# Activation-engine start of the PEER slot loop, and its ordering against the stores of the overlapped input projection

A Trainium2 kernel in raw Bass, reviewed for correctness before it was run.

## The reference

~~~python
import math, functools
import jax, jax.numpy as jnp
from jax import lax
import numpy as np
D_MODEL = 1024
BATCH = 1
SEQ = 1024
DEPTH = 1
DEC_BATCH = 8
DEC_SEQ = 8
PAST_LEN = 512
PAGE_SIZE = 128
DA_HEADS = 4
DA_HD = 64
DA_VD = 2 * DA_HD
DA_WIDTH = DA_HEADS * DA_VD
DA_QK = DA_HEADS * 2 * DA_HD
RW_HEADS = 8
RW_HD = 64
RW_WIDTH = RW_HEADS * RW_HD
RW_W_RANK = 64
RW_A_RANK = 64
RW_G_RANK = 128
RW_PROJ = 3 * RW_WIDTH + RW_W_RANK + RW_A_RANK + RW_G_RANK
RW_GN_EPS = 64e-5
MIX_WIDTH = DA_WIDTH + RW_WIDTH
IN_PROJ = 2 * DA_QK + DA_WIDTH + RW_PROJ
PEER_HEADS = 8
PEER_NKEYS = 128
PEER_EXPERTS = PEER_NKEYS * PEER_NKEYS
PEER_KD = 128
PEER_TOPK = 16
PEER_CHUNK = 128
ROPE_THETA = 10000.0
Q_BLOCK = 128
NORM_EPS = 1e-6
NEG_INF = -1e30
kernel_name = 'hybrid_diffattn_rwkv7_peer_step'
def rms_norm(x, g):
    xf = x.astype(jnp.float32)
    y = xf * lax.rsqrt(jnp.mean(xf * xf, axis=-1, keepdims=True) + NORM_EPS)
    return (y * g.astype(jnp.float32)).astype(x.dtype)
def rope(x, pos):
    half = DA_HD // 2
    inv = ROPE_THETA ** (-jnp.arange(half, dtype=jnp.float32) / half)
    ang = pos.astype(jnp.float32)[:, None] * inv[None, :]
    cos = jnp.cos(ang)[None, :, None, None, :]
    sin = jnp.sin(ang)[None, :, None, None, :]
    xf = x.astype(jnp.float32)
    x1, x2 = xf[..., :half], xf[..., half:]
    return jnp.concatenate([x1 * cos - x2 * sin, x1 * sin + x2 * cos], axis=-1).astype(x.dtype)
def diff_attend(q, k, v, q_pos, k_pos, lam):
    s = jnp.einsum('bqhcd,bkhcd->bhcqk', q.astype(jnp.float32), k.astype(jnp.float32)) * (DA_HD ** -0.5)
    mask = k_pos[None, :] <= q_pos[:, None]
    p = jax.nn.softmax(jnp.where(mask, s, NEG_INF), axis=-1)
    a = p[:, :, 0] - lam * p[:, :, 1]
    return jnp.einsum('bhqk,bkhe->bqhe', a, v.astype(jnp.float32))
def attend_prompt(q, k, v, lam, pos):
    B, T = q.shape[0], q.shape[1]
    nb = T // Q_BLOCK
    qb = jnp.moveaxis(q.reshape(B, nb, Q_BLOCK, DA_HEADS, 2, DA_HD), 1, 0)
    pb = pos.reshape(nb, Q_BLOCK)
    ob = lax.map(lambda a: diff_attend(a[0], k, v, a[1], pos, lam), (qb, pb))
    return jnp.moveaxis(ob, 0, 1).reshape(B, T, DA_HEADS, DA_VD)
def attend_sample(q, k, v, lam, pos, k_cache, v_cache, page_table):
    Bd, T = q.shape[0], q.shape[1]
    past = page_table.shape[1] * PAGE_SIZE
    kp = k_cache[page_table].reshape(Bd, past, DA_HEADS, 2, DA_HD)
    vp = v_cache[page_table].reshape(Bd, past, DA_HEADS, DA_VD)
    k_all = jnp.concatenate([kp, k.astype(kp.dtype)], axis=1)
    v_all = jnp.concatenate([vp, v.astype(vp.dtype)], axis=1)
    k_pos = jnp.arange(past + T, dtype=jnp.int32)
    return diff_attend(q, k_all, v_all, pos, k_pos, lam)
def rwkv_time_mix(p, shift0, S0, mu, w0, w_up, a0, a_up, g_up, k_k, k_a, r_k, ln_w, ln_b):
    B, T, _ = p.shape
    W = RW_WIDTH
    p_prev = jnp.concatenate([shift0[:, None].astype(p.dtype), p[:, :-1]], axis=1)
    ps = p + (p_prev - p) * mu
    r, k, v = ps[..., :W], ps[..., W:2 * W], ps[..., 2 * W:3 * W]
    o = 3 * W
    xw = ps[..., o:o + RW_W_RANK]
    o += RW_W_RANK
    xa = ps[..., o:o + RW_A_RANK]
    o += RW_A_RANK
    xg = ps[..., o:o + RW_G_RANK]
    w = -jax.nn.softplus(-(w0 + jnp.tanh(xw) @ w_up)) - 0.5
    decay = jnp.exp(-jnp.exp(w.astype(jnp.float32)))
    a = jax.nn.sigmoid(a0 + xa @ a_up)
    g = jax.nn.sigmoid(xg) @ g_up
    heads = lambda t: t.reshape(B, T, RW_HEADS, RW_HD).astype(jnp.float32)
    r, k, v, a, decay = heads(r), heads(k), heads(v), heads(a), heads(decay)
    kk = k * k_k.reshape(RW_HEADS, RW_HD).astype(jnp.float32)
    kk = kk / jnp.maximum(jnp.sqrt(jnp.sum(kk * kk, axis=-1, keepdims=True)), 1e-12)
    k = k * (1.0 + (a - 1.0) * k_a.reshape(RW_HEADS, RW_HD).astype(jnp.float32))
    def step(S, inp):
        r_t, w_t, k_t, v_t, kk_t, b_t = inp
        sa = jnp.einsum('bhij,bhj->bhi', S, -kk_t)
        S = S * w_t[:, :, None, :] + sa[..., None] * b_t[:, :, None, :] + v_t[..., None] * k_t[:, :, None, :]
        return S, jnp.einsum('bhij,bhj->bhi', S, r_t)
    tm = lambda t: jnp.moveaxis(t, 1, 0)
    S, y = lax.scan(step, S0.astype(jnp.float32), (tm(r), tm(decay), tm(k), tm(v), tm(kk), tm(kk * a)))
    y = jnp.moveaxis(y, 0, 1)
    mean = jnp.mean(y, axis=-1, keepdims=True)
    var = jnp.mean(jnp.square(y - mean), axis=-1, keepdims=True)
    y = ((y - mean) * lax.rsqrt(var + RW_GN_EPS)).reshape(B, T, W)
    y = y * ln_w.astype(jnp.float32) + ln_b.astype(jnp.float32)
    bonus = jnp.sum(r * k * r_k.astype(jnp.float32), axis=-1, keepdims=True) * v
    y = (y + bonus.reshape(B, T, W)) * g.astype(jnp.float32)
    return y.astype(p.dtype), S, p[:, -1]
def peer_ffn(h, wq, sub_keys, u_tab, v_tab):
    B, T, D = h.shape
    n = B * T
    xt = h.reshape(n, D)
    n_pad = (-n) % PEER_CHUNK
    xc = jnp.pad(xt, ((0, n_pad), (0, 0))).reshape(-1, PEER_CHUNK, D)
    def chunk(xb):
        q = (xb @ wq).reshape(PEER_CHUNK, PEER_HEADS, 2, PEER_KD)
        s = jnp.einsum('thcd,hcnd->thcn', q.astype(jnp.float32), sub_keys.astype(jnp.float32))
        sv, si = lax.top_k(s, PEER_TOPK)
        cand = (sv[:, :, 0, :, None] + sv[:, :, 1, None, :]).reshape(PEER_CHUNK, PEER_HEADS, -1)
        cidx = (si[:, :, 0, :, None] * PEER_NKEYS + si[:, :, 1, None, :]).reshape(PEER_CHUNK, PEER_HEADS, -1)
        bv, bi = lax.top_k(cand, PEER_TOPK)
        eidx = jnp.take_along_axis(cidx, bi, axis=-1)
        gate = jax.nn.softmax(bv, axis=-1)
        u = u_tab[eidx]
        v = v_tab[eidx]
        act = jax.nn.gelu(jnp.einsum('thkd,td->thk', u, xb))
        return jnp.einsum('thk,thkd->td', (gate * act.astype(jnp.float32)).astype(xb.dtype), v)
    out = lax.map(chunk, xc).reshape(-1, D)[:n]
    return out.reshape(B, T, D)
def trunk_layer(x, pos, attend, wkv0, shift0, lam, lam_init, attn_norm, w_in, w_out, da_subln,
                rw_mu, rw_w0, rw_w_up, rw_a0, rw_a_up, rw_g_up, rw_k_k, rw_k_a, rw_r_k, rw_ln_w, rw_ln_b,
                ffn_norm, peer_wq, peer_sub_keys, peer_u, peer_v):
    B, T, _ = x.shape
    xn = rms_norm(x, attn_norm)
    proj = xn @ w_in
    q = rope(proj[..., :DA_QK].reshape(B, T, DA_HEADS, 2, DA_HD), pos)
    k = rope(proj[..., DA_QK:2 * DA_QK].reshape(B, T, DA_HEADS, 2, DA_HD), pos)
    v = proj[..., 2 * DA_QK:2 * DA_QK + DA_WIDTH].reshape(B, T, DA_HEADS, DA_VD)
    p_rw = proj[..., 2 * DA_QK + DA_WIDTH:]
    o_da = attend(q, k, v, lam)
    o_da = rms_norm(o_da, da_subln) * (1.0 - lam_init)
    o_rw, wkv, shift = rwkv_time_mix(p_rw, shift0, wkv0, rw_mu, rw_w0, rw_w_up, rw_a0, rw_a_up, rw_g_up,
                                     rw_k_k, rw_k_a, rw_r_k, rw_ln_w, rw_ln_b)
    mixed = jnp.concatenate([o_da.reshape(B, T, DA_WIDTH).astype(x.dtype), o_rw], axis=-1)
    h = x + mixed @ w_out
    h = h + peer_ffn(rms_norm(h, ffn_norm), peer_wq, peer_sub_keys, peer_u, peer_v)
    return h, k.reshape(B, T, DA_HEADS, 2 * DA_HD), v, wkv, shift
def setup_inputs(seed: int = 0) -> dict:
    key = jax.random.key(seed)
    ks = jax.random.split(key, 40)
    f32 = jnp.float32
    nrm = lambda kk, shape, s: jax.random.normal(kk, shape, f32) * s
    n_pages = PAST_LEN // PAGE_SIZE
    n_used = DEC_BATCH * n_pages
    n_pool = n_used + max(1, n_used // 4)
    page_table = jax.random.permutation(ks[0], n_pool)[:n_used].reshape(DEC_BATCH, n_pages).astype(jnp.int32)
    L = DEPTH
    return {
        'x_prompt': nrm(ks[1], (BATCH, SEQ, D_MODEL), 1.0),
        'x_sample': nrm(ks[2], (DEC_BATCH, DEC_SEQ, D_MODEL), 1.0),
        'cache_k': nrm(ks[3], (L, n_pool, PAGE_SIZE, DA_HEADS, 2 * DA_HD), 1.0),
        'cache_v': nrm(ks[4], (L, n_pool, PAGE_SIZE, DA_HEADS, DA_VD), 1.0),
        'state_wkv': nrm(ks[5], (L, DEC_BATCH, RW_HEADS, RW_HD, RW_HD), 0.5),
        'state_shift': nrm(ks[6], (L, DEC_BATCH, RW_PROJ), 1.0),
        'page_table': page_table,
        'attn_norm': 1.0 + nrm(ks[7], (L, D_MODEL), 0.01),
        'w_in': nrm(ks[8], (L, D_MODEL, IN_PROJ), D_MODEL ** -0.5),
        'w_out': nrm(ks[9], (L, MIX_WIDTH, D_MODEL), MIX_WIDTH ** -0.5),
        'da_lambda_q1': nrm(ks[10], (L, DA_HD), 0.1),
        'da_lambda_k1': nrm(ks[11], (L, DA_HD), 0.1),
        'da_lambda_q2': nrm(ks[12], (L, DA_HD), 0.1),
        'da_lambda_k2': nrm(ks[13], (L, DA_HD), 0.1),
        'da_subln': 1.0 + nrm(ks[14], (L, DA_VD), 0.01),
        'rw_mu': jax.random.uniform(ks[15], (L, RW_PROJ), f32, 0.0, 1.0),
        'rw_w0': jax.random.uniform(ks[16], (L, RW_WIDTH), f32, -6.0, 0.0),
        'rw_w_up': nrm(ks[17], (L, RW_W_RANK, RW_WIDTH), 0.5 * RW_W_RANK ** -0.5),
        'rw_a0': nrm(ks[18], (L, RW_WIDTH), 0.5),
        'rw_a_up': nrm(ks[19], (L, RW_A_RANK, RW_WIDTH), 0.5 * RW_A_RANK ** -0.5),
        'rw_g_up': nrm(ks[20], (L, RW_G_RANK, RW_WIDTH), RW_G_RANK ** -0.5),
        'rw_k_k': 0.85 + nrm(ks[21], (L, RW_WIDTH), 0.05),
        'rw_k_a': 1.0 + nrm(ks[22], (L, RW_WIDTH), 0.05),
        'rw_r_k': nrm(ks[23], (L, RW_HEADS, RW_HD), 0.1),
        'rw_ln_w': 1.0 + nrm(ks[24], (L, RW_WIDTH), 0.01),
        'rw_ln_b': nrm(ks[25], (L, RW_WIDTH), 0.01),
        'ffn_norm': 1.0 + nrm(ks[26], (L, D_MODEL), 0.01),
        'peer_wq': nrm(ks[27], (L, D_MODEL, PEER_HEADS * 2 * PEER_KD), D_MODEL ** -0.5),
        'peer_sub_keys': nrm(ks[28], (L, PEER_HEADS, 2, PEER_NKEYS, PEER_KD), PEER_KD ** -0.5),
        'peer_u': nrm(ks[29], (L, PEER_EXPERTS, D_MODEL), D_MODEL ** -0.5),
        'peer_v': nrm(ks[30], (L, PEER_EXPERTS, D_MODEL), PEER_HEADS ** -0.5),
        'final_norm': 1.0 + nrm(ks[31], (D_MODEL,), 0.01),
    }
def reference(x_prompt, x_sample, cache_k, cache_v, state_wkv, state_shift, page_table,
              attn_norm, w_in, w_out, da_lambda_q1, da_lambda_k1, da_lambda_q2, da_lambda_k2, da_subln,
              rw_mu, rw_w0, rw_w_up, rw_a0, rw_a_up, rw_g_up, rw_k_k, rw_k_a, rw_r_k, rw_ln_w, rw_ln_b,
              ffn_norm, peer_wq, peer_sub_keys, peer_u, peer_v, final_norm):
    B, T_p = x_prompt.shape[0], x_prompt.shape[1]
    T_s = x_sample.shape[1]
    past = page_table.shape[1] * PAGE_SIZE
    pos_p = jnp.arange(T_p, dtype=jnp.int32)
    pos_s = past + jnp.arange(T_s, dtype=jnp.int32)
    yp, ys = x_prompt, x_sample
    kp_l, vp_l, wp_l, sp_l, ks_l, vs_l, ws_l, ss_l = [], [], [], [], [], [], [], []
    for l in range(DEPTH):
        lam_init = 0.8 - 0.6 * math.exp(-0.3 * l)
        f = lambda t: t.astype(jnp.float32)
        lam = (jnp.exp(jnp.sum(f(da_lambda_q1[l]) * f(da_lambda_k1[l])))
               - jnp.exp(jnp.sum(f(da_lambda_q2[l]) * f(da_lambda_k2[l]))) + lam_init)
        shared = (attn_norm[l], w_in[l], w_out[l], da_subln[l], rw_mu[l], rw_w0[l], rw_w_up[l], rw_a0[l],
                  rw_a_up[l], rw_g_up[l], rw_k_k[l], rw_k_a[l], rw_r_k[l], rw_ln_w[l], rw_ln_b[l],
                  ffn_norm[l], peer_wq[l], peer_sub_keys[l], peer_u[l], peer_v[l])
        att_p = functools.partial(attend_prompt, pos=pos_p)
        att_s = functools.partial(attend_sample, pos=pos_s, k_cache=cache_k[l], v_cache=cache_v[l],
                                  page_table=page_table)
        wkv0_p = jnp.zeros((B, RW_HEADS, RW_HD, RW_HD), jnp.float32)
        shift0_p = jnp.zeros((B, RW_PROJ), x_prompt.dtype)
        yp, kp, vp, wp, sp = trunk_layer(yp, pos_p, att_p, wkv0_p, shift0_p, lam, lam_init, *shared)
        ys, ks_, vs, ws, ss = trunk_layer(ys, pos_s, att_s, state_wkv[l], state_shift[l], lam, lam_init, *shared)
        kp_l.append(kp)
        vp_l.append(vp)
        wp_l.append(wp.astype(x_prompt.dtype))
        sp_l.append(sp)
        ks_l.append(ks_.astype(cache_k.dtype))
        vs_l.append(vs.astype(cache_v.dtype))
        ws_l.append(ws.astype(state_wkv.dtype))
        ss_l.append(ss.astype(state_shift.dtype))
    y_prompt = rms_norm(yp, final_norm)
    y_sample = rms_norm(ys, final_norm)
    k_prompt = jnp.stack(kp_l)
    v_prompt = jnp.stack(vp_l)
    wkv_prompt = jnp.stack(wp_l)
    shift_prompt = jnp.stack(sp_l)
    k_sample = jnp.stack(ks_l)
    v_sample = jnp.stack(vs_l)
    wkv_sample = jnp.stack(ws_l)
    shift_sample = jnp.stack(ss_l)
    return (y_prompt, y_sample, k_prompt, v_prompt, wkv_prompt, shift_prompt, k_sample, v_sample, wkv_sample, shift_sample)
_drawn_inputs = setup_inputs
def setup_inputs(seed=0):
    import zlib
    import numpy as np
    out = dict(_drawn_inputs(seed))
    spreads = {}
    factors = {'attn_norm': 2.896,
     'da_lambda_q1': 6.027,
     'da_subln': 27.966,
     'rw_ln_w': 34.733,
     'rw_ln_b': 34.478,
     'ffn_norm': 20.401,
     'final_norm': 33.55}
    for name, (base, spread) in spreads.items():
        noise = np.random.default_rng([zlib.crc32(name.encode()), seed]).standard_normal(out[name].shape)
        drawn = base * np.exp(spread * noise) if base else spread * noise
        out[name] = __import__('jax').numpy.asarray(drawn.astype(out[name].dtype))
    for name, factor in factors.items():
        out[name] = (out[name] * factor).astype(out[name].dtype)
    return out
~~~

## The kernel before

This version failed with a data race:

~~~text
RaceCondition: Single-core race (core 0)
WRITE(pe_hnR) without proper synchronization with prior op READ(ip_o) that updates pe_ip_stored1 to 1056, but this WRITE only waited on pe_ip_stored1 >= 1024. The prior op is SDMA packets on HWDGE queue of SP (qSPDynamicHW) engines 0,1,2,3,4,5,6,7,8,9,10,11,12,13,14,15 (#224 on engine 0).
Prior Instruction I-517 :  SP DMACopy wait:S[pe_ip_split]>=35 out=[dt.float32@scratch_moved_rows_set+1608960:[[1792, 128], [1, 256]]] in=[dt.float32@ip_o_set+2048:[[3072, 128], [1, 256]]] queue=qSPDynamicHW mode=Copy oob_is_err=True cce_op=AluOpType.bypass single_packet=False ant_dge_precooked=True  update:S[pe_ip_stored1]+=16
Current Instruction I-19459 : ACT Activation wait:S[pe_fg_hnR_done]>=1 out=[dt.float32@pe_hnR_set:[[2048, 128], [1, 512]]] in=[dt.float32@pe_psH_set:[[512, 128], [1, 512]], 0, 1, 0] func=ActivationFunctionType.Copy  update:S[pe_fg_hnR_ready]++1
~~~

Parts that the change does not touch are left out, as marked.

~~~python
from contextlib import ExitStack
import numpy as np
import concourse.bass as bass
from concourse import mybir
F32 = mybir.dt.float32
U32 = mybir.dt.uint32
I32 = mybir.dt.int32
ALU = mybir.AluOpType
ACT = mybir.ActivationFunctionType
AX_X = mybir.AxisListType.X
P = 128
D = 1024
KD = D // P
SEQ = 1024
PT = SEQ // P
NT = PT + 1
ROWS = NT * P
SB, ST = 8, 8
SROWS = SB * ST
PAST = 512
PAGE = 128
NPAGE = PAST // PAGE
H = 4
HD = 64
VD = 128
QK = H * 2 * HD
RH = 8
RD = 64
RW = RH * RD
RP = 3 * RW + 64 + 64 + 128
IN = 2 * QK + H * VD + RP
CH = 64
GN_EPS = 64e-5
EPS = 1e-6
NEG = -1e30
LAM0 = 0.2
PH = 8
NK = 128
TOPK = 16
ONE = 1
# ... lines 41 to 49 left out
class Mem:
    def __init__(self, nc, ctx, tag):
        self.nc, self.ctx, self.tag, self.sems = nc, ctx, tag, []
    def sb(self, name, shape, dt=F32):
        return self.ctx.enter_context(self.nc.sbuf_tensor(f"{self.tag}_{name}", shape, dt))
    def ps(self, name, shape, dt=F32):
        return self.ctx.enter_context(self.nc.psum_tensor(f"{self.tag}_{name}", shape, dt))
    def sem(self, name, from_zero=False):
        sem = self.nc.alloc_semaphore(f"{self.tag}_{name}")
# ... lines 59 to 78 left out
LAST = NT - 1
NBUF = 7
BOUNCED = 2
NZ = 4
QW = 2 * NK
NJ = P // 8
QUART = D // 4
PER = NJ * PH
W = RW
NPAIR = RH // 2
LEVELS = 6
SLEVELS = 3
KEYS = PAST + ST
IG = 512
NG = (IN + IG - 1) // IG
NQ, NV = 2 * QK // IG, (2 * QK + H * VD) // IG
CW = 2 * QW
NC = PH * QW // CW
MOST = 4
NU = NG * NT
PASSES = ((0,), (1, 2, 3, 4), (5, 6, 7, 8))
UNITS = tuple((t, n) for tiles in PASSES for n in range(NG) for t in tiles)
# ... lines 101 to 112 left out
FOLD = fold_order()
def projection_steps():
    steps = [("turn", 0, 0), ("turn", 0, 1)]
    for g in range(NU):
        steps += [("unit", g, 0), ("unit", g, 1)] + [("turn", t, half) for t, half in turns_after(g)]
        if g == NG - 1:
            steps += [("fold", u, 0) for u in range(len(FOLD))]
    return tuple(steps)
IP = projection_steps()
IP_STEPS = len(IP) + 3
IP_FIRST = IP.index(("fold", 0, 0))
IP_COST = {"unit": 3.4, "turn": 1.0, "fold": 1.0, "end": 0.5}
def ip_cost(i):
    return IP_COST[IP[i][0] if i < len(IP) else "end"]
IP_HALF = IP.index(("unit", 5 * NG + 2, 0))
FILL = (((("ip", (0, IP_FIRST)),),),
        ((("ip", (IP_FIRST, IP_HALF)),), (("gap", 4), ("tm", 0), ("at", 0), ("op", 0))),
        ((("ip", (IP_HALF, IP_STEPS)),), (("tm", 1), ("at", 1), ("op", 1)), (("topk", 0),)))
DURING = tuple((("tm", t + 2), ("at", t + 2), ("op", t + 2)) for t in range(LAST - 1))
COST = {"gap": 3.0, "tm": 1.9, "at": 1.3, "op": 2.2, "topk": 1.8}
COST_LAST_AT = 3.3
LAST_OP_BY = 64
TM_LABELS = tuple(k for k in range(66) if k not in (1, 4, 5, 13))
TM_LABELS_LAST = tuple(sorted(TM_LABELS + (48.25, 48.5, 48.75, 52.25, 52.5, 52.75)))
AT_STEPS = 45
SB_STEPS = 6
SB_LEAD = 10
SB_LONG = 12
OP_STEPS = 32
TOPK_STEPS = 8 * PH // 2 + 6
TOPK_FROM, TOPK_FROM_LAST, TOPK_TO = 2, 66, 120
ACT_LAG, SUM_LAG = 2, 3
# ... lines 145 to 189 left out
def peer(nc, T):
    slots = [(t, j, h) for t in range(NT) for j in range(NJ if t < LAST else NJ // 2) for h in range(PH)]
    TOTAL = len(slots)
# ... lines 193 to 195 left out
    FIRST_IN, CONSTS_IN, TM_CONSTS_IN = 2, 7, 15
    NA, ND = 9, 4
    LO_TANH, LO_READY, KK_SQUARED, LO_COPIED, KK_ROOT, G_COPIED, ZA_TANH, LW_READY, E_READY = range(1, 1 + NA)
    MIXED, KK_SCALED, KK_SUM, SCALED = range(1, 1 + ND)
# ... lines 200 to 242 left out
    def last_of(load):
        return max(g for g in range(NU) if load_of(g) == load)
    def last_unit(t):
        return UNITS.index((t, NG - 1))
# ... lines 247 to 252 left out
    hn_rows = nc.dram_tensor("scratch_hn_rows", (ROWS, D), F32, kind="Internal").ap()
    kept_rows = nc.dram_tensor("scratch_kept_rows", (ROWS, RP), F32, kind="Internal").ap()
    moved_rows = nc.dram_tensor("scratch_moved_rows", (1 + ROWS, RP), F32, kind="Internal").ap()
    moved_shift = nc.dram_tensor("scratch_moved_shift", (SB, RP), F32, kind="Internal").ap()
    wk_rows = nc.dram_tensor("scratch_wk_rows", (NC, P, 4, KD * NK), F32, kind="Internal").ap()
    with ExitStack() as ctx:
# ... lines 259 to 273 left out
        Z = m.sb("Z", [P, NZ, 56])
# ... lines 275 to 357 left out
        with ExitStack() as early:
# ... lines 359 to 367 left out
            with ExitStack() as inner:
                i_ = Mem(nc, inner, "tm")
                X = i_.sb("X", [P, RH, CH])
                R_ = i_.sb("R", [P, W])
                SA = i_.sb("SA", [P, W])
# ... lines 373 to 378 left out
        with ExitStack() as early:
# ... lines 380 to 382 left out
            AT = e.sb("AT", [P, SEQ])
# ... lines 384 to 388 left out
        with ExitStack() as early:
            e = Mem(nc, early, "at")
            kpT = e.sb("kpT", [P, H, PAST])
            QB = e.sb("QB", [P, SB, H, 4, ST])
# ... lines 393 to 420 left out
        with ExitStack() as early:
# ... lines 422 to 433 left out
            with ExitStack() as inner:
                i_ = Mem(nc, inner, "tm")
                AB = i_.sb("AB", [P, RH, 2, CH])
                AK = i_.sb("AK", [P, RH, 2, CH])
                ML = i_.sb("ML", [P, 2, RH, CH])
# ... lines 439 to 456 left out
        B = m.ps("B", [P, 4, 512])
# ... lines 458 to 472 left out
        ip_x_in = [m.sem(f"ip_x_in{i}") for i in range(2)]
        ip_stored = [m.sem(f"ip_stored{i}") for i in range(2)]
        wk = sems("wk", "keys_in done")
        wk_stored = [m.sem(f"wk_stored{i}") for i in range(2)]
# ... lines 477 to 495 left out
        def quarters(ap, t):
            n = 4 if t < LAST else 2
            return [ap[bass.ds(t * P, 32 * n), x * QUART:(x + 1) * QUART].rearrange("(g r) c -> r g c", r=32)
                    for x in range(4)]
        def stored_of(units, i):
            return sum(48 if n >= NV else 16 for _, n in UNITS[i:units:2])
        def split_of(units):
            return sum(1 for _, n in UNITS[:units] if n >= NV)
        @block.sync
        def _(sp):
            def project_stored(units):
                for i in range(2):
                    sp.wait_ge(ip_stored[i], stored_of(units, i))
            def load_w(i):
                name, n = loads[i]
# ... lines 511 to 518 left out
            def store_unit(g):
                t, n = UNITS[g]
                cn = cols_of(n)
                if n < NQ:
                    sp.wait_ge(ip["rotated"], rotated_of(g + 1))
                    sp.dma_start(T["q" if n == 0 else "k_all"][rows(t), :], ip_o[:, g % 2, 0, :]
                                 ).then_inc(ip_stored[g % 2], 16)
                    return
                sp.wait_ge(ip["copied"], copied_of(g + 1))
                at_ = slice((n - NV) * IG, (n - NV) * IG + cn)
                sp.dma_start(T["v_all"][rows(t), :] if n < NV else T["p_all"][rows(t), at_],
                             ip_o[:, g % 2, 0, 0:cn]).then_inc(ip_stored[g % 2], 16)
                if n >= NV:
                    sp.wait_ge(ip["split"], split_of(g + 1))
                    sp.dma_start(moved_rows[1 + t * P:1 + (t + 1) * P, at_], ip_o[:, g % 2, 1, 0:cn]
                                 ).then_inc(ip_stored[g % 2], 16)
                    sp.dma_start(kept_rows[rows(t), at_], ip_o[:, g % 2, 2, 0:cn]).then_inc(ip_stored[g % 2], 16)
            def store_fold(u):
                c_ = FOLD[u][1]
# ... lines 538 to 584 left out
            def load_p(t):
                project_stored(last_unit(t) + 1)
                R = rows_of(t)
# ... lines 588 to 651 left out
            def project_out(t):
                R = rows_of(t)
# ... lines 654 to 710 left out
            def slot(n):
                t, k = n // PER, n % PER
                if n == 0:
                    project_stored(NU)
                    load_y(0)
                if t and k == 4:
# ... lines 717 to 729 left out
        def _(pool):
# ... lines 731 to 803 left out
            def slot(n):
                t, j, h = slots[n]
                b = n % NBUF
                if n == 0:
                    for i in range(2):
                        pool.wait_ge(ip_stored[i], stored_of(NU, i))
                if n == begin(t):
                    pool.wait_ge(c["idx_ready"], t + 1)
# ... lines 812 to 817 left out
        def _(pe):
# ... lines 819 to 884 left out
            def mix_in_time(t):
                if t == 0:
                    pe.wait_ge(tm_const_in, 16 * TM_CONSTS_IN)
                for t in (t,):
                    R, smp = rows_of(t), int(t == LAST)
                    G = 1 if smp else 2
                    NL = SLEVELS if smp else LEVELS
                    for k in tm_labels(t):
# ... lines 893 to 905 left out
                        if k == 14:
# ... lines 907 to 910 left out
                            NS = SB if smp else 4
# ... lines 912 to 1130 left out
            def project_out(t):
                R = rows_of(t)
# ... lines 1133 to 1231 left out
        def _(act):
            act.wait_ge(set_up, 7)
            def project(part):
                for i in range(*part):
# ... lines 1236 to 1243 left out
                    if kind == "unit" and q_ == 1 and UNITS[g][1] >= NQ:
                        t, n = UNITS[g]
                        act.wait_ge(ip["done"], g + 1)
                        act.wait_ge(ip_stored[g % 2], stored_of(g, g % 2))
                        act.wait_ge(ip["scaled"], t + 1)
                        nc.scalar.activation(ip_o[:, g % 2, 0, 0:cols_of(n)], ipB[:, bank_of(g), 0:cols_of(n)], ACT.Copy,
# ... lines 1250 to 1265 left out
            def mix_in_time(t):
                for t in (t,):
                    R, smp = rows_of(t), int(t == LAST)
                    G = 1 if smp else 2
                    NL = SLEVELS if smp else LEVELS
                    for k in tm_labels(t):
# ... lines 1272 to 1299 left out
                        if k == 15:
# ... lines 1301 to 1304 left out
                            NS = SB if smp else 4
                            nc.scalar.activation(ep[:, :, 0:NS], B[:, 1, 0:NPAIR * NS].rearrange("p (n k) -> p n k", n=NPAIR),
                                                 ACT.Exp).then_inc(s["act_part"], 1)
                        if k in (20, 21):
                            for n in ((0, 1) if k == 20 else (2, 3)):
                                dst = (qrT, bkT)[n // 2][:, n % 2, :, 0:R]
                                act.wait_ge(s["turned"], 4 * t + n + 1)
                                nc.scalar.activation(dst, B[:, (n + 1) % 4, :].rearrange("p (n t) -> p n t", n=NPAIR)[:, :, 0:R],
                                                     ACT.Copy).then_inc(s["copied"], 1)
                        lv = (k - 27) // 4 + 1
                        if 27 <= k < 47 and lv < NL and (k - 27) % 4 == 1:
                            act.wait_ge(s["x_done"], LEVELS * t + lv + 1)
                            nc.scalar.activation(X[0:R].rearrange("p (f h) k -> p f (h k)", f=2), B[0:R, 0:2, 0:256],
                                                 ACT.Copy).then_inc(s["x_copied"], 1)
                        cc, kc = int(k - 48) // 6, (k - 48) % 6
                        if 48 <= k < 48 + 6 * G:
                            u = 2 * t + cc
                            cp = slice(cc * CH, (cc + 1) * CH)
                            if kc == 1:
                                act.wait_ge(s["r_done"], u + 1)
                                nc.scalar.activation(R_[cp], B[cp, 2, :], ACT.Copy, scale=-1.0).then_inc(s["r_copied"], 1)
                            if kc == 3:
                                act.wait_ge(s["sa_done"], u + 1)
                                nc.scalar.activation(SA[cp], B[cp, 3, :], ACT.Copy).then_inc(s["sa_copied"], 1)
                        if k == 61:
                            act.wait_ge(s["y_centered"], t + 1)
                            nc.scalar.activation(R_[0:R], yc[0:R], ACT.Square).then_inc(s["y_squared"], 1)
                        if k == 63:
                            act.wait_ge(s["y_sum"], t + 1)
                            nc.scalar.activation(hs[0:R, 4, :], hs[0:R, 3, :], ACT.Sqrt, bias=eps[0:R, 1:2],
                                                 scale=1.0 / RD).then_inc(s["y_root"], 1)
                        yield
            def attend(t):
                if t == LAST:
                    yield from attend_sample()
                    return
                for t in (t,):
                    n = (t + 1) * P
                    for k in range(AT_STEPS):
                        h, kh = (k - 7) // 8, (k - 7) % 8
                        u = t * H + h
                        if 7 <= k < 39:
                            if kh == 2:
                                for cc in range(2):
                                    act.wait_ge(at["max_ready"], 2 * u + cc + 1)
                                    nc.scalar.activation(prob[:, cc, 0:n], B[:, 2 * cc:2 * cc + 2, :].rearrange(
                                        "p b k -> p (b k)")[:, 0:n], ACT.Exp, bias=mx[:, cc:cc + 1],
                                        accum_out=sums[:, cc:cc + 1]).then_inc(at["exp_done"], 1)
                            if kh == 5:
                                act.wait_ge(at["A_turned"], u + 1)
                                nc.scalar.activation(AT[:, 0:n], B[:, 0:2, :].rearrange("p b k -> p (b k)")[:, 0:n],
                                                     ACT.Copy).then_inc(at["AT_ready"], 1)
                            if kh == 7:
                                act.wait_ge(at["pv_done"], u + 1)
                                nc.scalar.activation(mix[:, h * VD:(h + 1) * VD], B[:, 0, 0:VD], ACT.Copy).then_inc(at["o_copied"], 1)
                        if k == 40:
                            square(t, P)
                        if k == 42:
                            root(t, P)
                        yield
            def square(t, R):
                act.wait_ge(at["o_copied"], H * min(t + 1, PT) + (1 if t == LAST else 0))
                nc.scalar.activation(at_sq[t == LAST][0:R], mix[0:R, 0:H * VD], ACT.Square).then_inc(at["o_squared"], 1)
            def root(t, R):
                act.wait_ge(at["o_sums"], t + 1)
                nc.scalar.activation(hst[0:R, 1, :], hst[0:R, 0, :], ACT.Sqrt, bias=eps[0:R, 0:1],
                                     scale=1.0 / VD).then_inc(at["o_root"], 1)
            def attend_sample():
                for k in range(SB_LEAD):
                    yield
                for k in range(SB_STEPS * (SB - 1) + SB_LONG):
                    for b in range(SB):
                        kb = k - SB_STEPS * b
                        if kb in (1, 3):
                            act.wait_ge(at["kp_turned"], 2 * b + (kb + 1) // 2)
                            act.wait_ge(at["scored"], 2 * PT * H + b)
                            nc.scalar.activation(kpT[:, kb - 1:kb + 1, :].rearrange("p h k -> p (h k)"),
                                                 B[:, 0:2, :].rearrange("p h k -> p (h k)"), ACT.Copy).then_inc(at["kp_copied"], 1)
                        if kb == 6:
                            act.wait_ge(at["max_ready"], 2 * PT * H + b + 1)
                            act.wait_ge(at["ATs_done"], b)
                            nc.scalar.activation(sprob[:, 0:PAST], B[:, 2, :], ACT.Exp, bias=mx[:, 0:1], accum_out=sums[:, 0:1])
                            nc.scalar.activation(sprob[:, PAST:KEYS], B[:, 3, 0:ST], ACT.Exp, bias=mx[:, 0:1],
                                                 accum_out=sums[:, 1:2]).then_inc(at["exp_done"], 1)
                        if kb == 11:
                            act.wait_ge(at["pv_done"], PT * H + b + 1)
                            nc.scalar.activation(oT[:, :, b * ST:(b + 1) * ST],
                                                 B[:, 0, 0:H * ST].rearrange("p (h t) -> p h t", h=H),
                                                 ACT.Copy).then_inc(at["oT_copied"], 1)
                    yield
                for k in range(5):
                    if k == 0:
                        act.wait_ge(at["pv_done"], PT * H + SB + 1)
                        nc.scalar.activation(mix[0:SROWS, 0:H * VD], B[0:SROWS, 0, :],
                                             ACT.Copy).then_inc(at["o_copied"], 1)
                        square(LAST, SROWS)
                    if k == 2:
                        root(LAST, SROWS)
                    yield
            def project_out(t):
                R = rows_of(t)
                for k in range(OP_STEPS):
                    if k == 5:
                        for half in range(2):
                            act.wait_ge(op["turned"], 2 * t + half + 1)
                            nc.scalar.activation(op_mT[:, 4 * half:4 * half + 4, 0:R],
                                                 B[:, half, :].rearrange("p (k t) -> p k t", k=4)[:, :, 0:R],
                                                 ACT.Copy).then_inc(op["copied"], 1)
                    if k == 15:
                        act.wait_ge(op["added"], t + 1)
                        if t >= 3:
                            act.wait_ge(f["hnR_done"], 2 * NJ * (t - 2))
                        nc.scalar.activation(op_hn_of(t)[0:R], op_h[0:R], ACT.Square, accum_out=st[0:R, 16:17]
                                             ).then_inc(op["squared"], 1)
                        act.wait_ge(op["squared"], t + 1)
                        nc.scalar.activation(st[0:R, 17:18], st[0:R, 16:17], ACT.Sqrt, bias=eps[0:R, 0:1],
                                             scale=1.0 / D).then_inc(op["root"], 1)
                    if k == 18:
                        for half in range(2):
                            act.wait_ge(op["hn_turned"], 2 * t + half + 1)
                            nc.scalar.activation(mix[:].rearrange("p (k t) -> p k t", k=KD)[:, 4 * half:4 * half + 4, 0:R],
                                                 B[:, half, :].rearrange("p (k t) -> p k t", k=4)[:, :, 0:R],
                                                 ACT.Copy).then_inc(op["hnT"], 1)
                    if k >= 21 and k % 3 == 0 and (k - 21) // 3 < NC:
                        n_ = (k - 21) // 3
                        act.wait_ge(op["scores_done"], NC * t + n_ + 1)
                        if t:
                            act.wait_ge(c["sc_read"], PH * (t - 1) + 2 * n_ + 2)
                        nc.scalar.activation(scores[0:R, 2 * n_:2 * n_ + 2, :].rearrange("p h n -> p (h n)"), B[0:R, n_, :],
                                             ACT.Copy).then_inc(op["sc_copied"], 1)
                    yield
            def topk(t):
                for k in range(TOPK_STEPS):
                    if k == TOPK_STEPS - 5:
                        act.wait_ge(c["below_ready"], t + 1)
                        nc.scalar.activation(best[:], best[:], ACT.Exp).then_inc(c["exp_done"], 1)
                    yield
            def make_pick(g_):
                j = slots[g_ * PH][1]
                act.wait_ge(f["hnR_done"], 2 * g_)
                nc.scalar.activation(pick[:], ident[:, 8 * j:8 * j + 8].unsqueeze(2).broadcast_to([P, 8, TOPK]),
                                     ACT.Copy).then_inc(f["pick_ready"], 1)
            def repeat_hn(g_, half):
                act.wait_ge(f["hnR_done"], 2 * g_ + half + 1)
                if g_ >= 2 and half == 0:
                    act.wait_ge(f["dotted"], (g_ - 1) * PH)
                nc.scalar.activation(hnR[:, g_ % 2, half * 512:(half + 1) * 512], psH[:], ACT.Copy).then_inc(f["hnR_ready"], 1)
            def norm_y(t):
                G = 4 if t < LAST else 2
                act.wait_ge(f["out_taken"], t + 1)
                for n in range(4):
                    act.wait_ge(f["y_squared"], 4 * t + n)
                    nc.scalar.activation(junk, y[:, min(n, G - 1), :], ACT.Square, accum_out=st[:, 4 + n:5 + n]
                                         ).then_inc(f["y_squared"], 1)
            def root_y(t):
                act.wait_ge(f["y_summed"], t + 1)
                nc.scalar.activation(st[:, 8:12], psW[:, 0:4], ACT.Sqrt, bias=eps[:, 0:1],
                                     scale=1.0 / D).then_inc(f["y_root"], 1)
            def gate(n):
                col, h = n % NBUF, slots[n][2]
                act.wait_ge(f["dotted"], n + 1)
                nc.scalar.activation(gelu[:, col:col + 1], dot[:, col:col + 1], ACT.Gelu_apprx_tanh).then_inc(f["gelu_done"], 1)
                if h == 0:
                    act.wait_ge(f["gl_ready"], n // PH + 1)
                act.wait_ge(f["gelu_done"], n + 1)
                if n >= NZ:
                    act.wait_ge(f["v_used"], n - NZ + 1)
                nc.scalar.activation(Z[:, n % NZ, 24:32], gl[:, n // PH % 2, h, :], ACT.Copy,
                                     scale=gelu[:, col:col + 1]).then_inc(f["Z_ready"], 1)
            def slot(n):
                t, j, h = slots[n]
                if n == 0:
                    act.wait_ge(const_in, 16 * CONSTS_IN)
                    make_pick(0)
                    repeat_hn(0, 0)
                    repeat_hn(0, 1)
                if n - h + PH < TOTAL:
                    if h == 0:
                        make_pick(n // PH + 1)
                    if h in (4, 7):
                        repeat_hn(n // PH + 1, (h - 4) // 3)
                if n >= ACT_LAG:
                    gate(n - ACT_LAG)
                if t and n == begin(t) + 5:
                    norm_y(t - 1)
                if t and n == begin(t) + 11:
                    root_y(t - 1)
            junk = psW[:, 256:512]
            run(slot, {"ip": project, "tm": mix_in_time, "at": attend, "op": project_out, "topk": topk})
            for n in range(TOTAL - ACT_LAG, TOTAL):
                gate(n)
            norm_y(LAST)
            root_y(LAST)
        @block.vector
        def _(dve):
            dve.wait_ge(set_up, 7)
            dve.wait_ge(first_in, 16 * FIRST_IN)
            chain = Chain(dve, dve_chain)
            def constants():
                dve.wait_ge(const_in, 16 * CONSTS_IN)
                nc.vector.reduce_sum(mod8[:], ident[:].rearrange("p (j i) -> p i j", i=8), axis=AX_X)
                nc.vector.reduce_sum(by8[:], ident[:].rearrange("p (j i) -> p j i", i=8), axis=AX_X)
                for x in range(4):
                    nc.vector.reduce_sum(mod32[:, x, :], ident[:].rearrange("p (x r) -> p r x", r=32), axis=AX_X)
                chain(nc.vector.reduce_sum(lane[:], ident[:].rearrange("p (i k) -> p i k", i=8), axis=AX_X))
                for i in range(2):
                    nc.vector.tensor_tensor_reduce(lam_pr[:, i, :], lam_in[:, 2 * i, :], lam_in[:, 2 * i + 1, :], 1.0,
                                                   0.0, ALU.mult, ALU.add, lam[:, 2 + i:3 + i])
                nc.vector.memset(hst[:], 0.0).then_inc(at["lam_dots"], 1)
                dve.wait_ge(at["lam_exp"], 1)
                chain(nc.vector.tensor_tensor(lam[:, 2:3], lam[:, 1:2], lam[:, 0:1], ALU.subtract))
                chain(nc.vector.tensor_scalar(lam[:, 3:4], lam[:, 2:3], LAM0, None, ALU.subtract))
            def turn_x(t, half):
                dve.wait_ge(ip["turned"], 2 * t + half + 1)
                if t >= MOST:
                    dve.wait_ge(ip["done"], last_unit(t - MOST) + 1)
                nc.vector.tensor_tensor(ip_xT[:, t % MOST, 4 * half:4 * half + 4, :], psW[:].rearrange("p (k t) -> p k t", k=4),
                                        ip_g[:, 4 * half:4 * half + 4].unsqueeze(2).broadcast_to([P, 4, P]),
                                        ALU.mult).then_inc(ip["xT"], 1)
            def scale_rope(t):
                dve.wait_ge(ip["squared"], t + 1)
                dve.wait_ge(ip_rope_in[t % MOST], 16 * (t // MOST + 1))
                chain(nc.vector.reciprocal(ip_r[:, 2, t:t + 1], ip_r[:, 1, t:t + 1]))
                rope = ip_rope[:, t % MOST].rearrange("p a d -> p (a d)")
                nc.vector.tensor_scalar(rope, rope, ip_r[:, 2, t:t + 1], None, ALU.mult).then_inc(ip["scaled"], 1)
            def rotate(g):
                rope = ip_rope[:, UNITS[g][0] % MOST]
                cos = rope[:, 0:2, :].unsqueeze(1).broadcast_to([P, 2 * H, 2, 32])
                src = ipB[:, bank_of(g), :].rearrange("p (h s d) -> p h s d", h=2 * H, s=2)
                pr = ip_turn[:, 0, :].rearrange("p (h s d) -> p h s d", h=2 * H, s=2)
                sw = ip_turn[:, 1, :].rearrange("p (h s d) -> p h s d", h=2 * H, s=2)
                dve.wait_ge(ip["done"], g + 1)
                dve.wait_ge(ip["scaled"], UNITS[g][0] + 1)
                dve.wait_ge(ip["rotated"], rotated_of(g))
                nc.vector.tensor_tensor(pr, src, cos, ALU.mult)
                for half in range(2):
                    sin = rope[:, 2 + half, :].unsqueeze(1).broadcast_to([P, 2 * H, 32])
                    last = nc.vector.tensor_tensor(sw[:, :, half, :], src[:, :, 1 - half, :], sin, ALU.mult)
                chain(last)
                dve.wait_ge(ip_stored[g % 2], stored_of(g, g % 2))
                nc.vector.tensor_tensor(ip_o[:, g % 2, 0, :], ip_turn[:, 0, :], ip_turn[:, 1, :], ALU.add
                                        ).then_inc(ip["rotated"], 1)
            def split(g):
                cn, at_ = cols_of(UNITS[g][1]), (UNITS[g][1] - NV) * IG
                src = ip_o[:, g % 2, 0, 0:cn]
                dve.wait_ge(ip["copied"], copied_of(g + 1))
                dve.wait_ge(ip["mu_in"], 16)
                dve.wait_ge(ip_stored[g % 2], stored_of(g, g % 2))
                chain(nc.vector.tensor_tensor(ip_o[:, g % 2, 1, 0:cn], src, mu[:, at_:at_ + cn], ALU.mult))
                nc.vector.tensor_tensor(ip_o[:, g % 2, 2, 0:cn], src, ip_o[:, g % 2, 1, 0:cn], ALU.subtract
                                        ).then_inc(ip["split"], 1)
            def project(part):
                for i in range(*part):
                    if 1 <= i <= len(IP):
                        kind, g, q_ = IP[i - 1]
                        if kind == "turn":
                            turn_x(g, q_)
                        if kind == "unit" and q_ == 1 and UNITS[g][1] < NQ:
                            rotate(g)
                        if kind == "unit" and q_ == 1 and UNITS[g][1] >= NV:
                            split(g)
                        if kind == "fold" and FOLD[g][2] == 1:
                            fold_keys(g)
                    if 2 <= i < len(IP) + 2:
                        kind, g, q_ = IP[i - 2]
                        if kind == "turn" and q_ == 1:
                            scale_rope(g)
                    if i == IP_FIRST:
                        dve.wait_ge(ip["shift_in"], 16)
                        dve.wait_ge(ip["mu_in"], 16)
                        nc.vector.tensor_tensor(p[0:SB, :], p[0:SB, :], mu[0:SB, :], ALU.mult).then_inc(ip["shifted"], 1)
                        constants()
                    yield
            def fold_keys(u):
                what, c_, _ = FOLD[u]
                dve.wait_ge(wk["done"], u + 1)
                if what == "T":
                    nc.vector.tensor_copy(wqT[:, c_ % 2, 512:1024], ipB[:, fold_bank(u), :]).then_inc(wk_out[1], 1)
                else:
                    dve.wait_ge(wk_stored[c_ % 2], 16 * (c_ // 2))
                    nc.vector.tensor_copy(wkc[:, c_ % 2, 4:8, :], ipB[:, fold_bank(u), :].rearrange("p (k n) -> p k n", k=4)
                                          ).then_inc(wk_out[1], 1)
            def heads(ap, n=RH):
                return ap.rearrange("p (h d) -> p h d", h=n)
            def over(ap, R):
                return ap.unsqueeze(2).broadcast_to([R, RH, RD])
            def mix_in_time(t):
                if t == 0:
                    dve.wait_ge(tm_const_in, 16 * TM_CONSTS_IN)
                for t in (t,):
                    R, smp = rows_of(t), int(t == LAST)
                    G = 1 if smp else 2
                    NL = SLEVELS if smp else LEVELS
                    v = ps[0:R, 2 * W:3 * W]
                    eyeb = eye[0:R].unsqueeze(1).broadcast_to([R, RH, CH])
                    def level_mask(n):
                        nc.vector.tensor_tensor(ML[0:R, n % 2], AB[0:R, :, 0, :],
                                                lev[0:R, n, :].unsqueeze(1).broadcast_to([R, RH, CH]),
                                                ALU.mult).then_inc(s["ml_ready"], 1)
                    for k in tm_labels(t):
                        if k == 3:
                            if t in (0, LAST):
                                if smp:
                                    dve.wait_ge(s["sstate_in"], 96)
                                chain(nc.vector.tensor_tensor(cum_x[:], cum[:], ident[:], ALU.subtract))
                            dve.wait_ge(s["p_in"], 32 + 32 * t if t < LAST else 32 * PT + 160)
                            nc.vector.tensor_tensor(ps[0:R], ps[0:R], p[0:R], ALU.add).then_inc(s["dve_part"], 1)
                        if k == 6:
                            dve.wait_ge(s["dve_part"], ND * t + MIXED)
                            if t:
                                dve.wait_ge(op["scores_done"], NC * t)
                            nc.vector.tensor_tensor(kk[0:R], ps[0:R, W:2 * W], vec["k_k"][0:R], ALU.mult).then_inc(s["dve_part"], 1)
                        if k == 8:
                            dve.wait_ge(s["act_part"], NA * t + KK_SQUARED)
                            nc.vector.reduce_sum(hs[0:R, 0, :], heads(e_in[0:R]), axis=AX_X).then_inc(s["dve_part"], 1)
                        if k == 10:
                            dve.wait_ge(s["act_part"], NA * t + KK_ROOT)
                            chain(nc.vector.tensor_scalar(hs[0:R, 1, :], hs[0:R, 1, :], 1e-12, None, ALU.max))
                            chain(nc.vector.reciprocal(hs[0:R, 2, :], hs[0:R, 1, :]))
                            chain(nc.vector.tensor_tensor(heads(kk[0:R]), heads(kk[0:R]), over(hs[0:R, 2, :], R), ALU.mult))
                        if k == 14:
                            dve.wait_ge(s["act_part"], NA * t + LW_READY)
                            nc.vector.tensor_tensor(bb[0:R], kk[0:R], da[0:R], ALU.mult)
                            chain(nc.vector.scalar_tensor_tensor(k2[0:R], da[0:R], 1.0, vec["k_a"][0:R], ALU.subtract, ALU.mult))
                            chain(nc.vector.scalar_tensor_tensor(k2[0:R], k2[0:R], 1.0, ps[0:R, W:2 * W], ALU.add, ALU.mult))
                        if k == 15:
                            chain(nc.vector.tensor_tensor(yc[0:R], ps[0:R, 0:W], k2[0:R], ALU.mult))
                            chain(nc.vector.tensor_tensor(yc[0:R], yc[0:R], vec["r_k"][0:R], ALU.mult))
                        if k == 16:
                            dve.wait_ge(s["act_part"], NA * t + E_READY)
                            nc.vector.tensor_tensor(rt[0:R], ps[0:R, 0:W], e_in[0:R], ALU.mult)
                            chain(nc.vector.reduce_sum(hs[0:R, 6, :], heads(yc[0:R]), axis=AX_X))
                        if k == 17:
                            nc.vector.tensor_tensor(bt[0:R], bb[0:R], e_out[0:R], ALU.mult)
                            nc.vector.tensor_tensor(kt[0:R], k2[0:R], e_out[0:R], ALU.mult)
                        if k == 18:
                            nc.vector.tensor_tensor(kq[0:R], kk[0:R], e_bef[0:R], ALU.mult).then_inc(s["dve_part"], 1)
                        if k in (23, 24):
                            n = k - 23
                            dve.wait_ge(s["paired"], 2 * t + n + 1)
                            for i in range(2):
                                last = nc.vector.tensor_tensor(
                                    (AB, AK)[n][0:R, i::2].rearrange("p h k t -> p h (k t)"),
                                    B[0:R, (1, 2, 3, 0)[2 * n + i], :].rearrange("p (h k) -> p h k", h=4),
# ... lines 1649 to 1872 left out
            def project_out(t):
                R = rows_of(t)
# ... lines 1875 to 1887 left out
            def topk(t):
                R = rows_of(t)
# ... lines 1890 to 2015 left out
def host_arrays(inputs):
# ... lines 2017 to 2068 left out
    pos[SEQ:SEQ + SROWS] = PAST + np.tile(np.arange(ST), SB)
# ... lines 2070 to 2074 left out
CONSTS = ("ident", "rope", "causal", "new_mask", "coef", "pick", "prow", "iota16", "eye", "cum_p", "cum_s", "tot_p",
# ... lines 2076 to 2080 left out
OUTS = {"y_all": (ROWS, D), "k_all": (ROWS, QK), "v_all": (ROWS, H * VD), "p_all": (ROWS, RP),
        "wkv_p": (P, RH // 2, RD), "wkv_s": (P, RH // 2, SB, RD)}
SCRATCH = {"q": (ROWS, QK), "mixed": (ROWS, D), "h": (ROWS, D)}
def kernel(**inputs):
# ... lines 2085 to 2089 left out
    for name, v in a.items():
        arrays[f"in_{name}"] = v
        T[name] = nc.dram_tensor(f"in_{name}", v.shape, mybir.dt.from_np(v.dtype), kind="ExternalInput").ap()
    for name, shape in OUTS.items():
        T[name] = nc.dram_tensor(f"out_{name}", shape, F32, kind="ExternalOutput").ap()
    for name, shape in SCRATCH.items():
        T[name] = nc.dram_tensor(f"scratch_{name}", shape, F32, kind="Internal").ap()
# ... lines 2097 to 2108 left out
~~~

## The change

The kernel overlaps the input projection with time mixing, attention, output projection and top-k. It then starts the PEER slots, whose buffers reuse SBUF that the projection held. Before its first slot, the activation engine now waits until both projection output buffers have been fully stored. This matches the waits that the sync and pool queues already make before they load into the reused region.

~~~diff
--- before.py
+++ after.py
@@ -1474,8 +1474,10 @@
             def slot(n):
                 t, j, h = slots[n]
                 if n == 0:
                     act.wait_ge(const_in, 16 * CONSTS_IN)
+                    for i in range(2):
+                        act.wait_ge(ip_stored[i], stored_of(NU, i))
                     make_pick(0)
                     repeat_hn(0, 0)
                     repeat_hn(0, 1)
                 if n - h + PH < TOTAL:
~~~

## The check

The check is the build for the chip, then a run in the instruction-level simulator with its race detector on. The run must end, and the outputs must be finite and agree with the reference within bounds. The ways it can end:

A. it passes
B. a data race: two accesses to the same memory (SBUF, PSUM or DRAM) that nothing orders, a PSUM bank conflict among them
C. a semaphore race: a wait that different increments can meet, or an increment or clear that is not ordered with a wait and can change what the wait sees
D. deadlock or hang: instructions wait on each other for ever, whether the build finds the cycle, the simulator stops, or the run times out
E. NaN or inf turns up in an output or on the way
F. wrong values: finite, but they differ from the reference by more than the check allows
G. a read of memory that was never written or still holds another tile's data, or an access out of bounds
H. the build refuses the kernel: no space, an operand or instruction that the hardware rules do not allow, or a check of the builder such as low-precision accumulation
I. the chip stops the program with an error

## The review, before the run

**Reported hazard.** `hnR` overlaps `ip_o`, and the write comes from `repeat_hn(0, 0)`. The sync queue's stores read `ip_o` and increment `ip_stored[g % 2]`. Previously the activation engine had waited only for the stores before its own last unit.

**Counts.** `IN` is 3328, so `NG` is 7, `NU` is 63 and `NV` is 3. A unit with `n >= NV` makes three stores (48); any other makes one (16).
- Odd units: 112 in the first pass, then 480 in each of the other two, giving 1072.
- Even units: 128 + 480 + 480 = 1088.
- Last odd unit, g = 61: its copy waits for `stored_of(61, 1)`, which is 1024. Its stores bring the count to 1040, 1056 and 1072, matching the report's "1056 … only waited >= 1024".
- Last even unit, g = 62: the old wait was 1040 of 1088, so the other buffer had the same gap.

The new loop waits for 1088 and 1072. These are final totals and no later DMA increments these semaphores, so no other increment can meet the waits early. The Trainium skill's DMA page says that only the full count shows that every engine's share has finished; these waits ask for exactly that.

**Partial waits on the same semaphores.** A store of unit g + 2 needs the copy or rotate of g + 2, which waits for `stored_of(g + 2, …)`. Stores of successive units on one semaphore therefore never mix, and the old waits stay sound.

**Deadlock.** The sync queue issues every `store_unit` in the `FILL` phases, before its own slot 0, where it calls `project_stored(NU)`. Those stores need `ip["copied"]`, `ip["rotated"]` and `ip["split"]`, all produced in `FILL`. The activation engine also finishes `FILL` before slot 0. Of the overlapped stages, only `op(t)` with t >= 3 waits on `hnR_done`, and that runs during later slots. No cycle appears.

**Other projection memory under `hnR`.** `hnR` has 2048 elements per partition and starts inside `ip_o`, so it may run past its end.
- Vector work on `mu` and `ip_turn` precedes or belongs to `split(62)`, whose increment gates the last stores. It is therefore ordered through `ip_stored[0]`.
- Projection matmuls precede the copies through `ip["done"]`.
- The rope load is waited for in `scale_rope`, ahead of `ip["scaled"]`.
- The `wkc` stores must finish before op reads `wk_rows`. Scores then reach the activation engine through `op["scores_done"]`. The load's wait is not shown.

**Other writers into reused memory.**
- Pool gathers wait for both totals at n == 0.
- `load_y(0)` follows `project_stored(NU)`.
- A vector dot product needs `hnR_ready`, so it now inherits the order.
- A vector write in slot 0 that precedes any such wait cannot be excluded, since that code is not shown.

**Slot-loop reuse.**
- `hnR[:, g_ % 2]`: the wait `f["dotted"], (g_ - 1) * PH` covers every slot of group g_ - 2. Safe.
- `pick`: `make_pick` waits for `hnR_done >= 2 * g_`, so earlier groups have read it. Safe.
- `Z`: `v_used >= n - NZ + 1` covers the previous user of its slot. Safe.
- `op_hn_of(t)`: `2 * NJ * (t - 2)` covers all repeats of tile t - 3. Safe if there are three buffers.
- `psW`: `norm_y` starts long after the last transpose and is gated by `out_taken`. Safe from the lines shown.

**Shapes and numerics.** The change adds no operand, arithmetic or buffer. Values, NaN and build legality are as before, though the stopped run never reached the outputs.

**Least trust.** The vector engine's first slot, and the code past slot 0 in general, deserve the least trust. The earlier run stopped at the first `hnR` write, so another alias of the projection region could still surface. No visible line shows one.

A 0.60, B 0.23, C 0.03, D 0.04, E 0.01, F 0.05, G 0.02, H 0.01, I 0.01

Forecast: A.

## The result

The version passed the check. It also gave the right result on a Trainium2 chip.

## Why

The two versions differ only in the loop before `make_pick(0)`. The earlier one stopped with a race, and this one passed. That pins the cause to the activation engine's missing order against the stores of `ip_o`.

**What collided.** The reported write waits for `pe_fg_hnR_done` at 1. `repeat_hn` waits for `2 * g_ + half + 1`, so this is `repeat_hn(0, 0)`. The reported read starts at element 2048 of a 3072-element row, which is `ip_o[:, 1, 1, 0:256]`. Its destination offset is 1608960 = 897 · 1792 + 1536, so tile 7 and column group 6. In `UNITS` that is unit 61. The read is its `moved_rows` store, the second of its three.

**Why the old order was too weak.** The engine's last wait on `ip_stored[1]` was for its own copy of unit 61: `act.wait_ge(ip_stored[g % 2], stored_of(g, g % 2))`, which is 1024. That covers stores before unit 61. Unit 61's own stores raise the count to 1040, 1056 and 1072, and nothing on this engine waited for them.

**Why the new order is enough.** `act.wait_ge(ip_stored[i], stored_of(NU, i))` asks for 1088 and 1072. Those are the totals of all stores on each semaphore, so the waits cannot pass while one is outstanding. They stand before both `make_pick(0)` and the first `repeat_hn`, so every slot write of this engine comes later in its in-order queue.

**Memory beyond `ip_o`.** If the two reported patterns share bytes, `hnR` starts between elements 1537 and 2303 of the `ip_o` row. Its 2048 elements then run past element 3071 and stay clear of `ip_o[:, 0]`. The wait on `ip_stored[0]` can still matter for what follows `ip_o`. The `moved_rows` and `kept_rows` stores of unit 62 wait for `split_of(g + 1)`, so the total of 1088 also puts the last `split`, with its read of `mu`, before the slots.

**No deadlock.** In code order, sync's `store_unit` calls precede its own `project_stored(NU)` at slot 0. They need `ip["copied"]`, `ip["rotated"]` and `ip["split"]`, whose producers are the `project` steps listed in `FILL`. The activation engine reaches its new wait only at slot 0. The passing run confirms that no holder stands behind it.

**Small slips that would weaken or break it (not run).**
- Waiting for `stored_of(NU, 0)` on both semaphores would hang: `ip_stored[1]` ends at 1072 and never reaches 1088.
- Using `stored_of(NU - 1, i)` would still give 1072 for the odd buffer but only 1040 for the even one, leaving unit 62 open.
- Placing the loop after `repeat_hn(0, 0)` would leave the reported write as it was.

**The later slots.** They reuse `hnR` under `act.wait_ge(f["dotted"], (g_ - 1) * PH)` and `Z` under `f["v_used"], n - NZ + 1`. The earlier run had stopped before judging them; this run accepts them.

**Not settled.** No run has only one of the two waits, so it is not shown whether the even one is needed. The layout after `ip_o` is not shown either. What orders the vector engine's first slot is not visible; only the pass says that it is ordered.

## On a chip

The simulator's race check concerns ordering, while on a chip an unordered activation write and DMA read collide or not by timing; the final totals remove that dependence for these stores. The Trainium skill's DMA page supports this by saying that only the full count means all the data has landed. The result adds that this version was right on a Trainium2 chip.

## The review in hindsight

The forecast was right. The deciding step was the count: 1072 and 1088 as totals, 1024 as the old bound, and unit 61's three increments matching the reported 1056. Following `split(62)` through its stores to `ip_stored[0]` settled the vector reads of `mu`, one part of the question of memory past `ip_o`.

One thing is left unsaid at "so the other buffer had the same gap". The wait was indeed short there, but the reported offsets, if they share bytes, put the start of `hnR` after element 1536. It then never touches `ip_o[:, 0]`. The even wait therefore can matter for other memory, but not for an overlap of `hnR` with `ip_o[:, 0]`. The same arithmetic would have turned "may run past its end" into a certainty.

The 0.23 on a further race rested on code not visible, chiefly the vector engine's first slot. The run showed no race there.

## What to carry to other kernels

When a buffer takes over memory that an earlier phase stored by DMA, check each engine that writes it for a wait on the final store totals, its own or one inherited through the signal of an engine that waited. A wait made while reusing the old buffer covers only the stores before that reuse. Compute the total for each semaphore separately, since alternating buffers may carry different numbers of stores. Use the offsets in a race report to place the two buffers against each other, then ask what else lies under the new one.
